# A change to a kernel

A Trainium2 kernel in raw Bass. Each change is traced through the code before it is run; then its result is given, and at the end why.

## The inputs

From the reference program:

~~~python
D_MODEL = 1024
BATCH = 1
SEQ = 256
DEPTH = 2
RET_WIDTH = D_MODEL // 2
RET_HEAD_DIM = 64
RET_HEADS = RET_WIDTH // RET_HEAD_DIM
DIFF_WIDTH = D_MODEL - RET_WIDTH
DIFF_HEAD_DIM = 64
DIFF_V_DIM = 2 * DIFF_HEAD_DIM
DIFF_HEADS = DIFF_WIDTH // DIFF_V_DIM
MIX_WIDTH = RET_WIDTH + DIFF_WIDTH
D_IN_PROJ = 4 * RET_WIDTH + 3 * DIFF_WIDTH
D_FF = -(-8 * D_MODEL // (3 * 256)) * 256
CHUNK = 128
Q_BLOCK = 128
EPS = 1e-6
MIX_WIDTH_2 = D_MODEL
GROUP_WIDTH = MIX_WIDTH_2 // 4
MIX_HEAD_DIM = 64
MIX_HEADS = MIX_WIDTH_2 // MIX_HEAD_DIM
SC_WIDTH = GROUP_WIDTH
SC_KERNEL = 3
MLA_HEADS = 4
MLA_NOPE = 64
MLA_ROPE = 32
MLA_V = GROUP_WIDTH // MLA_HEADS
MLA_Q_RANK = 256
MLA_KV_RANK = 128
ROPE_THETA = 10000.0
CF_WIDTH = GROUP_WIDTH
CF_KERNEL = 31
SWA_Q_HEADS = 4
SWA_KV_HEADS = 2
SWA_HEAD_DIM = GROUP_WIDTH // SWA_Q_HEADS
WINDOW = 128
PEER_HEADS = 8
PEER_NKEYS = 128
PEER_EXPERTS = PEER_NKEYS * PEER_NKEYS
PEER_QDIM = 256
PEER_HALF = PEER_QDIM // 2
PEER_TOPK = 16
def setup_inputs(seed=0):
    out = dict(first_inputs(seed))
    for name, value in second_inputs(seed + 1).items():
        if name != "x":
            out[name + "_2"] = value
    return out
def setup_inputs(seed=0):
    import zlib
    import numpy as np
    out = dict(_drawn_inputs(seed))
    spreads = {}
    factors = {'ret_norm_g': 3.207,
     'dq_norm_g': 3.043,
     'dk_norm_g': 2.896,
     'diff_norm_g': 2.78,
     'mla_q_norm_2': 8.0,
     'mla_kv_norm_2': 7.001,
     'cf_dw_b_2': 4.803,
     'cf_ln_g_2': 7.205,
     'cf_ln_b_2': 6.94,
     'swa_sinks_2': 8.0,
     'mix_norm_g_2': 4.957}
    for name, (base, spread) in spreads.items():
        noise = np.random.default_rng([zlib.crc32(name.encode()), seed]).standard_normal(out[name].shape)
        drawn = base * np.exp(spread * noise) if base else spread * noise
        out[name] = __import__('jax').numpy.asarray(drawn.astype(out[name].dtype))
    for name, factor in factors.items():
        out[name] = (out[name] * factor).astype(out[name].dtype)
    return out
~~~

## The kernel

This version passes the check below. Parts that the changes do not touch are left out, as marked.

~~~python
from contextlib import ExitStack
import numpy as np
import concourse.bass as bass
from concourse import mybir
F32 = mybir.dt.float32
F32R = mybir.dt.float32r
BF16 = mybir.dt.bfloat16
U32 = mybir.dt.uint32
I32 = mybir.dt.int32
ALU = mybir.AluOpType
ACT = mybir.ActivationFunctionType
AX_X = mybir.AxisListType.X
P = 128
DEPTH = 2
SEQ = 256
D = 1024
TT = SEQ // P
DT = D // P
CH = 1024
D_FF = 2816
FF_BLOCKS = D_FF // P
EPS1 = 1e-6
EPS2 = 1e-5
ALPHA = (2 * DEPTH) ** 0.25
NEG = -1e30
REPLACED = -3.0e38
PI = 3.14159250
RH = 8
DH = 4
AH = 4
QK = 96
SC_K = 3
CF_K = 31
PH = 8
NK = 128
TOP = 16
PICKS = PH * TOP
N1_MIX = 8 + 5 * 4
N1 = N1_MIX + 8 + 3 * FF_BLOCKS
N2_MIX = 13 + 4 + 1
# ... lines 41 to 47 stand in the diff
ROT = 4
EXPERTS = NK * NK
PAIR_ROW = 2 * D
BATCH = 2
UNITS = TT * PH
ROWS = UNITS * TOP
TILE_ROWS = PH * TOP
UNIT_BATCHES = TOP // BATCH
SINGLES = 4
BATCH_ROWS = [range(n, n + BATCH) for n in range(0, ROWS - SINGLES, BATCH)] + [range(n, n + 1) for n in range(ROWS - SINGLES, ROWS)]
BATCHES = len(BATCH_ROWS)
DIAGS = 8
N2_QUERY = N2_MIX + 8
# ... lines 61 to 69 stand in the diff
ROW2 = dict(ln1_g=D, ln1_b=D, ln2_g=D, ln2_b=D, cf_g=256, cf_b=256, sinks=AH, table_at=1)
# ... lines 71 to 77 stand in the diff
        out[k] = (at, at + n)
        at += n
    return out, at
class Banks:
    def __init__(self, plan):
        self.index, self.slot, self.held, self.nth, self.chunks = {}, {}, {}, {}, {}
        count, chunks, latest = {}, 0, {}
        for at, (name, who, n) in enumerate(plan):
            chunks += n
            if name is None:
                continue
            if isinstance(who, str):
                count[who] = count.get(who, 0) + 1
                self.index[name] = len(self.index)
                self.nth[name] = (who, count[who])
            else:
                self.nth[name] = who
            self.slot[name] = at % ROT
            self.held[name] = latest.get(at % ROT)
            latest[at % ROT] = name
            self.chunks[name] = chunks
def plan1():
    p = [(f"xT{i}", "dve", 0) for i in range(4)]
    p += [("qk0", "act", 8 + 2), ("qk1", "act", 2), ("qk2", "act", 2)]
    p += [("dT0", "act", 0), ("dT1", "act", 0), ("qk3", "act", 2)]
    p += [(f"sc{k}", "dve", 0) for k in range(4)]
    p += [("rv0", "act", 4), ("rv1", "act", 0), ("dT2", "act", 0), ("dT3", "act", 0), ("rg0", "act", 4), ("rg1", "act", 0)]
    p += [(f"sc{k}", "dve", 0) for k in range(4, 2 * DH)]
    p += [("S0", "dve", 0), ("S1", "dve", 0), (None, None, 0), (None, None, 0), ("S2", "dve", 2), ("S3", "dve", 0)]
    p += [("dv0", "act", 2), ("dv1", "act", 0)]
    p += [(f"S{h}", "dve", 0) for h in range(4, RH)]
    p += [("aT0", "act", 0), ("aT1", "act", 0), ("do0", ("rows", 2 * TT), 0), ("do1", ("rows", 2 * TT), 0)]
    p += [("aT2", "act", 0), ("aT3", "act", 0), (None, None, 0), (None, None, 0)]
    p += [(f"mT{i}", "dve", 0) for i in range(4)] + [(None, None, 0), (None, None, 0)]
    p += [(f"fT{i}", "dve", 8 * (i == 0)) for i in range(4)]
    return Banks(p)
def plan2():
    p = [(f"xT{i}", "dve", 0) for i in range(4)]
    p += [("cfa", "act", 2), ("cfg", "act", 2), ("m0", "act", 4), ("m1", "act", 0), ("kr", "act", 1), ("swq", "act", 2),
          ("swk", "act", 1), ("cqT", "act", 0), ("ckvT", "act", 0), ("krT", "act", 0), ("scc", "act", 2)]
    p += [(f"ws{h}", "dve", 0) for h in range(AH)]
    p += [(n, "act", 0) for n in ("uq0", "uq1", "kv0", "kv1")] + [("sch", "dve", 2), ("scb", "act", 2)]
    p += [(n, "act", 0) for n in ("wT0", "wT1", "wT2", "scn", "wT3")] + [("scr", "dve", 0)]
# ... lines 121 to 126 left out
    for h in range(1, PH):
        p += [(f"q{h}", "act", 2), (f"rs{h}", "act", 0)]
    return Banks(p)
def pair_of(c, pairs, narrow):
    return c % pairs if c < narrow else c % QUERY_PAIRS
def used_before(c, pairs, narrow):
    return c - pairs + 1 if c < narrow else c - QUERY_PAIRS + 1
def two_blocks_kernel(nc, x_in, pos_in, stream, col1, row1, col2, row2, small2, sub2, inv_in, table, out):
# ... lines 135 to 138 left out
    with ExitStack() as ctx:
# ... lines 140 to 144 left out
        raw = sb("raw", [P, max(RAW1, RAW2), CH])
        RING = max(PAIR1, PAIR2)
# ... lines 147 to 149 left out
        after = sb("after", [P, 3 * P])
        before = sb("before", [P, 3 * P])
# ... lines 152 to 183 left out
        w_hi = [w_split[:, k, :] for k in range(RING)]
        w_lo = [w_split[:, 2 * RING - 1 - k, :] for k in range(RING)]
# ... lines 186 to 267 left out
        sub_sb = carve(2 * PH, NK)
# ... lines 269 to 282 left out
        rs = carve(TT, PH, 2, NK)
# ... lines 284 to 354 left out
        w_ready = [sem(f"w_ready{i}") for i in range(max(RAW1, RAW2))]
# ... lines 356 to 361 left out
        dve_lo_ready = sem("dve_lo_ready")
        w_used = sem("w_used")
# ... lines 364 to 396 left out
        outs_read = sem("outs_read")
        cfg_ready = sem("cfg_ready")
        cfmix_ready = sem("cfmix_ready")
        rope_ready = sem("rope_ready")
        cn_ready = sem("cn_ready")
        gexp_ready = sem("gexp_ready")
        gsub_ready = sem("gsub_ready")
        picks_ready = sem("picks_ready")
        dots_ready = sem("dots_ready")
        acts_ready = sem("acts_ready")
        gates_ready = sem("gates_ready")
        acts_gated = sem("acts_gated")
        diag_ready = sem("diag_ready")
        row_used = sem("row_used")
        tile_ready = sem("tile_ready")
        last = sem("layer_last")
        banks1, banks2 = plan1(), plan2()
        assert [4 + banks1.slot[f"fT{i}"] for i in range(2)] == [FF_BANK, FF_BANK + 1]
        def bank(banks, name):
            return ps[:, 4 + banks.slot[name], :]
        def open_bank(pe, banks, name):
            if banks.held[name] is not None:
                after_emptied(pe, banks, banks.held[name])
            return bank(banks, name)
        def take_bank(eng, banks, name):
            eng.wait_ge(bank_full, banks.index[name] + 1)
            return bank(banks, name)
        def after_emptied(eng, banks, name):
            who, n = banks.nth[name]
            eng.wait_ge(emptied[who], n)
        class Steps:
            def __init__(self, eng, s):
                self.eng, self.s, self.n = eng, s, 0
            def __call__(self, ins):
                ins.then_inc(self.s, 1)
                self.n += 1
            def settle(self):
                self.eng.wait_ge(self.s, self.n)
        def enter_layer(eng, name, n):
            eng.wait_ge(opened, n)
            eng.sem_inc(entered[name], 1)
        def leave_layer(eng, name, s, n):
            eng.wait_ge(s, n)
# ... lines 440 to 446 stand in the diff
        @block.sync
        def _(sp):
            def load(c, slot):
                sp.dma_start(raw[:, slot, :], stream[c]).then_inc(w_ready[slot], 16)
            def load_layer1(base, n, slots, params):
                for dst, src in params:
                    sp.dma_start(dst, src).then_inc(par_ready, 16)
                head = slots + n % slots
                for c in range(EARLY, head):
                    if c >= slots:
                        sp.wait_ge(lo_ready, c - slots + 1)
                    load(base + c, c % slots)
                with sp.Fori(0, (n - head) // slots) as i:
                    for k in range(slots):
                        sp.wait_ge(lo_ready, i * slots + (head + k - slots + 1))
                        load(base + i * slots + (head + k), (head + k) % slots)
            def load_early(base):
                for c in range(EARLY):
                    load(base + c, c)
            def load_layer2(base, params, late):
                for c in range(EARLY, N2):
                    if c >= RAW2:
                        low_part_made(sp, c - RAW2)
                    load(base + c, c % RAW2)
                    if c == RAW2 - 1:
                        for dst, src in params:
                            sp.dma_start(dst, src).then_inc(par_ready, 16)
# ... lines 474 to 481 stand in the diff
                sp.sem_clear(range(w_ready[0].num, w_ready[-1].num + 1))
                if following is not None:
                    load_early(following)
                for s in arrived.values():
                    sp.wait_ge(s, n)
                sp.sem_inc(first, 1)
                sp.wait_ge(first, 2)
                sp.sem_clear(range(first.num, last.num + 1))
                sp.sem_inc(opened, 1)
            with nc.allow_non_contiguous_dma(reason="256 positions"):
                sp.dma_start(pos_i, pos_in.rearrange("(t p) -> p t", p=P)).then_inc(setup_in, 16)
            sp.dma_start(invf, inv_in.partition_broadcast(P)).then_inc(setup_in, 16)
            sp.dma_start(x_res[:], x_in.rearrange("(t p) d -> p t d", p=P)).then_inc(x_loaded, 16)
            load_early(0)
            sp.wait_ge(x_loaded, 16)
            sp.sem_inc(opened, 1)
            with sp.Fori(0, DEPTH) as l:
                load_layer1(l * N1, N1, RAW1, ((col1_sb[:], col1[l]), (row1_sb, row1[l].partition_broadcast(P))))
                turn(l + 1, N1, N1, l * N1 + N1)
            def store_tile(t):
                sp.wait_ge(tile_ready, t + 1)
                sp.dma_start(out[t * P:(t + 1) * P], x_res[:, t, :]).then_inc(out_done, 16)
            def layer2(l, following):
                load_layer2(l * N2 + DEPTH * N1, ((col2_sb[:], col2[l]), (row2_sb[:], row2[l].partition_broadcast(P))),
                            ((small_sb, small2[l]), (sub_sb, sub2[l])))
# ... lines 507 to 513 stand in the diff
            sp.wait_ge(out_done, 16 * TT)
        CONSTS = 4
        MASKS = 3 + 3 * AH + 4
        LAST_SUMS = 2 + 2 * TT + TT
        @block.tensor
        def _(pe):
            class Stream:
                def __init__(self, slots, narrow, made):
                    self.slots, self.narrow, self.made, self.c, self.owed, self.fresh = slots, narrow, made, 0, 0, None
                def rows(self, d):
                    if self.fresh is not None and d % 2 == 0:
                        banks, name = self.fresh
                        after_emptied(pe, banks, f"{name}{d // 2}")
                        if d == DT - 2:
                            self.fresh = None
                def take(self):
                    self.made(self.c)
                    slot = pair_of(self.c, self.slots, self.narrow)
                    self.c += 1
                    return w_hi[slot], w_lo[slot]
                def mm(self, o, lhsT, rhs, start, stop, signal=None):
                    ins = nc.tensor.matmul(o, lhsT, rhs, start=start, stop=stop)
                    if signal is not None:
                        ins.then_inc(signal, 1)
                    elif self.owed:
                        ins.then_inc(w_used, self.owed)
                        self.owed = 0
                    return ins
                def mm3(self, o, a, b, start, stop, signal=None):
                    self.mm(o, a[0], b[0], start, False)
                    self.mm(o, a[0], b[1], False, False)
                    return self.mm(o, a[1], b[0], False, stop, signal)
            def part(pair, *at):
                return tuple(x[at] for x in pair)
            hT = (hT_hi, hT_lo)
            ALL = slice(None)
            def transpose_rows(w, banks, name, src, rows, also=None):
                bs = [open_bank(pe, banks, f"{name}{i}") for i in range(4)]
                for t in range(TT):
                    if rows is not None:
                        pe.wait_ge(rows_ready, rows + t + 1)
                    if also is not None:
                        also(t)
                    for i in range(4):
# ... lines 558 to 563 left out
                        elif w.owed:
                            ins.then_inc(w_used, w.owed)
# ... lines 566 to 574 left out
            def token_group(w, outs, signal, halfway=None):
                for c in range(DT // 2):
                    if c == DT // 4 and halfway is not None:
# ... lines 578 to 587 left out
            def hidden_blocks(w, n, ups, unroll, at_bank):
                per = ups + 1
                base = w.c
                def chunk(at, i):
                    pe.wait_ge(lo_ready, i * (unroll * per) + (base + at + 1))
                    slot = (base + at) % w.slots
                    return w_hi[slot], w_lo[slot]
                def way_in(at, i, parity, owed):
                    o = ps[:, at_bank + parity, :]
                    for k in range(ups):
# ... lines 598 to 600 left out
                        for d in range(DT):
                            w.rows(d)
                            w.mm3(o[:, k * SEQ:(k + 1) * SEQ], part(ww, ALL, d), part(hT, ALL, d), d == 0, d == DT - 1,
                                  None if d < DT - 1 else hid_full if k == ups - 1 else w_used)
                def way_out(at, i, parity, u, owed, start, stop):
# ... lines 606 to 608 left out
                    for t in range(TT):
                        for c in range(2):
                            end = t == TT - 1 and c == 1
                            w.mm3(acc[2 * t + c], (hidw_hi[:, parity, t * P:(t + 1) * P], hidw_lo[:, parity, t * P:(t + 1) * P]),
                                  part(ww, ALL, slice(c * 512, (c + 1) * 512)), start, stop,
                                  out_full if stop and c == 1 else w_used if end else None)
# ... lines 615 to 629 left out
            def block1():
# ... lines 631 to 718 left out
                def mix_turned(half, ready, n):
                    at = (2 * half, 2 * half + 1)
                    bs = [open_bank(pe, B, f"mT{i}") for i in at]
                    for t in range(TT):
                        pe.wait_ge(ready, n + t + 1)
                        for i, b in zip(at, bs):
# ... lines 725 to 730 left out
                            elif w.owed:
                                ins.then_inc(w_used, w.owed)
# ... lines 733 to 753 left out
            def block2():
                B = banks2
                w = Stream(PAIR2, N2_NARROW, lambda c: low_part_made(pe, c))
# ... lines 757 to 850 left out
                def mix_transposes(name, g, n):
                    b = open_bank(pe, B, name)
                    pe.wait_ge(mixnorm_ready, n)
                    for t in range(TT):
                        for k in range(2):
                            ins = nc.tensor.transpose(b[:, k * SEQ + t * P:k * SEQ + (t + 1) * P],
                                                      mix2[:, t, (2 * g + k) * P:(2 * g + k + 1) * P], ident[:])
                            if w.owed:
                                ins.then_inc(w_used, w.owed)
# ... lines 860 to 914 left out
                def rows_turned(t, i):
                    b = open_bank(pe, B, f"hT{2 * t + i}")
                    pe.wait_ge(rows_ready, t + 1)
                    for k in range(4):
                        f = 4 * i + k
                        ins = nc.tensor.transpose(b[:, k * P:(k + 1) * P], x_res[:, t, f * P:(f + 1) * P], ident[:])
                        if w.owed:
                            ins.then_inc(w_used, w.owed)
# ... lines 923 to 979 left out
                for b in range(OPENING, BATCHES):
                    u, at = BATCH_ROWS[b][0] // TOP, BATCH_ROWS[b][0] % TOP // BATCH
                    weighted_rows(b)
                    h = u + HEADS_FIRST
                    if b == OPENING:
                        key_scores(HEADS_FIRST - 1)
                    if h < PH and at == (2 if u == 0 else 0):
                        query(h, 0)
                    if h < PH and at == (4 if u == 0 else 2):
                        query(h, 1)
                    if h < PH and at == (6 if u == 0 else 5):
# ... lines 991 to 993 left out
            for n, layer in ((1, block1), (1 + DEPTH, block2)):
                with pe.Fori(0, DEPTH) as l:
# ... lines 996 to 999 left out
        def _(pool):
# ... lines 1001 to 1032 left out
            def low_part(c, at, raws, pairs, narrow):
                pool.wait_ge(hi_ready, c + 1)
                if at >= pairs:
                    pool.wait_ge(w_used, c - at + used_before(at, pairs, narrow))
                pair = pair_of(at, pairs, narrow)
                pool.tensor_tensor(w_lo[pair], raw[:, at % raws, :], w_hi[pair].bitcast(F32),
                                   ALU.subtract).then_inc(lo_ready, 1)
            def split_layer(n, raws, pairs, pause, between):
                turn = max(raws, pairs)
                head = max(turn, pause)
                head += (n - head) % turn
                for c in range(head):
                    if c == pause:
                        between()
                    low_part(c, c, raws, pairs, n)
                if pause == head:
                    between()
                with pool.Fori(0, (n - head) // turn) as i:
                    for k in range(turn):
                        low_part(i * turn + (head + k), head + k, raws, pairs, n)
            def gains_of_gate():
                T = pool.tensor_tensor
                after_emptied(pool, banks1, "rg1")
                pool.wait_ge(par_ready, 32)
                g = row1_sb[:, slice(*r1["ret_g"])].unsqueeze(1).broadcast_to([P, RH, 64])
                for t in range(TT):
                    x = rgate[:, t, :].rearrange("p (h c) -> p h c", h=RH)
                    T(x, x, g, ALU.mult).then_inc(rgate_ready, 1)
            def rotate():
                T = pool.tensor_tensor
                step = Steps(pool, pool_step)
                def turned(x, n):
                    return x.unsqueeze(2).broadcast_to([P, TT, n, 16])
                q1, q2 = qtok[:, :, :, 64:80], qtok[:, :, :, 80:96]
                k1, k2 = krt[:, :, 0:16], krt[:, :, 16:32]
                after_emptied(pool, banks2, "krT")
                pool.wait_ge(trig_ready, 2)
                for o, x, y in ((0, k1, cos_t[:]), (1, k2, sin_t[:]), (2, k2, cos_t[:]), (3, k1, sin_t[:])):
                    step(T(k_turn[:, o], x, y, ALU.mult))
                step.settle()
                k = [turned(k_turn[:, o], AH) for o in range(4)]
                step(T(kcat[:, :, :, 64:80], k[0], k[1], ALU.subtract))
                step(T(kcat[:, :, :, 80:96], k[2], k[3], ALU.add))
                after_emptied(pool, banks2, "uq1")
                for o, x, y in ((0, q1, cos_t), (1, q2, sin_t), (2, q2, cos_t), (3, q1, sin_t)):
                    step(T(q_turn[:, o], x, turned(y[:], AH), ALU.mult))
                step.settle()
                step(T(q1, q_turn[:, 0], q_turn[:, 1], ALU.subtract))
                step(T(q2, q_turn[:, 2], q_turn[:, 3], ALU.add))
                step.settle()
                after_emptied(pool, banks2, "kv1")
                pool.sem_inc(rope_ready, 1)
            def query_low_part(h, k):
                c = N2_QUERY + 2 * h + k
                low_part(c, c, RAW2, PAIR2, N2_NARROW)
            def fetch_rows():
                for c in range(2 * HEADS_FIRST - 2):
# ... lines 1090 to 1102 stand in the diff
                        pool.wait_ge(picks_ready, u + (2 if u else 1))
                    if n == FREE_SLOTS:
                        pool.wait_ge(w_used, N2_NARROW - 2)
                    if n == ALL_SLOTS_FROM:
                        pool.wait_ge(w_used, N2)
                        after_emptied(pool, banks2, f"rs{PH - 1}")
                    if row_before(n) is not None:
                        pool.wait_ge(row_used, rows_done(row_before(n)))
                    pool.indirect_dma_start(
                        out=slots[slot_of[n]], out_offset=None, in_=table,
                        in_offset=bass.IndirectOffsetOnAxis(ap=picked[:, u, at:at + 1], axis=0)).then_inc(row_landed[slot_of[n]], 16)
            with pool.Fori(0, DEPTH) as l:
                enter_layer(pool, "pool", l + 1)
                split_layer(N1, RAW1, PAIR1, N1_MIX + 1, gains_of_gate)
                leave_layer(pool, "pool", lo_ready, N1)
# ... lines 1118 to 1127 stand in the diff
        @block.scalar
        def _(act):
            A = nc.scalar.activation
            def root(n, std, ms, scale, eps):
                if n is not None:
                    act.wait_ge(ms_ready, n)
                A(std, ms, ACT.Sqrt, bias=eps[:, 0:1], scale=scale).then_inc(std_ready, 1)
            class Split:
                def __init__(self, raws, pairs, head, narrow):
                    self.raws, self.pairs, self.head, self.narrow, self.c = raws, pairs, head, narrow, 0
                def one(self, c, i=0, step=0):
                    slot = c % self.raws
                    act.wait_ge(w_ready[slot], i * (16 * step // self.raws) + 16 * (c // self.raws + 1))
                    if c >= self.pairs:
                        act.wait_ge(w_used, i * step + used_before(c, self.pairs, self.narrow))
                    A(w_hi[pair_of(c, self.pairs, self.narrow)], raw[:, slot, :], ACT.Copy).then_inc(hi_ready, 1)
                def upto(self, n):
                    n = min(n + AHEAD, self.head)
                    for c in range(self.c, n):
                        self.one(c)
                    self.c = max(self.c, n)
            def filled(B, w, name):
                w.upto(B.chunks[name])
                return take_bank(act, B, name)
            def empty_transposed(B, w, name, scale):
                for i in range(4):
                    b = filled(B, w, f"{name}{i}")
                    if scale is None:
                        ins = A(hT_hi[:, 2 * i:2 * i + 2, :], b.rearrange("p (k t) -> p k t", k=2), ACT.Copy)
                    else:
                        for k in range(2):
                            f = 2 * i + k
                            ins = A(hT_hi[:, f, :], b[:, k * SEQ:(k + 1) * SEQ], ACT.Copy, scale=scale[:, f:f + 1])
                    ins.then_inc(xhi_ready, 1)
            def mix_high(B, w, half):
                for i in (2 * half, 2 * half + 1):
                    b = filled(B, w, f"mT{i}")
                    A(hT_hi[:, 2 * i:2 * i + 2, :], b.rearrange("p (k t) -> p k t", k=2), ACT.Copy).then_inc(xhi_ready, 1)
            def empty(B, w, name, dst, n=512, func=ACT.Copy, scale=1.0):
                b = filled(B, w, name)
                A(dst, b[:, 0:n], func, scale=scale).then_inc(emptied["act"], 1)
            def hidden(w, base, n, ups, unroll, func, at_bank):
                per = ups + 1
# ... lines 1171 to 1185 left out
            def block1():
# ... lines 1187 to 1271 left out
                w.upto(B.chunks["fT0"])
# ... lines 1273 to 1280 left out
            def block2():
                B = banks2
                w = Split(RAW2, PAIR2, N2_QUERY + AHEAD, N2_NARROW)
# ... lines 1284 to 1327 left out
                def mix_high(name, g):
                    b = scy if name is None else take_bank(act, B, name).rearrange("p (k t) -> p k t", k=2)
# ... lines 1330 to 1333 left out
                w.upto(N2_MIX - 2)
# ... lines 1335 to 1354 left out
                w.upto(N2_MIX + 1)
# ... lines 1356 to 1365 left out
                w.upto(N2_MIX + 2)
                root(2, std_l, mv[:, :, 1], 1.0, eps2)
                turned("pT", 3)
                w.one(N2_MIX + 4)
# ... lines 1370 to 1374 left out
                w.one(N2_MIX + 5)
                root(4, std_x2[:, :, 4:8], ss_x2[:, :, 4:8], 1.0 / 64, eps2)
                mix_high("mTc", CF)
                w.one(N2_MIX + 6)
                mix_high("mTm", MLA)
                w.one(N2_MIX + 7)
                root(5, std_l[:, 0:1], mv[:, 0, 1:2], 1.0, eps2)
                w.one(N2_QUERY)
                w.one(N2_QUERY + 1)
                w.one(N2_QUERY + 2)
# ... lines 1385 to 1397 left out
                w.one(N2_QUERY + 3)
                def query_high_part(h, k):
                    w.one(N2_QUERY + 2 * h + k)
# ... lines 1401 to 1441 left out
                for b in range(OPENING + 1, BATCHES):
                    u, at = BATCH_ROWS[b][0] // TOP, BATCH_ROWS[b][0] % TOP // BATCH
                    diags_of(b)
                    h = u + HEADS_FIRST
                    if b == OPENING + 1:
                        gate_exp(1)
                    if b == UNIT_BATCHES:
                        gate_exp(2)
                    if h + 1 < PH and at == (4 if u == 0 else 2):
                        query_high_part(h + 1, 0)
                    if h < PH and at == (5 if u == 0 else 4):
                        empty_query(h)
                    if h + 1 < PH and at == (6 if u == 0 else 5):
# ... lines 1455 to 1457 left out
                    if h < PH and at == 7:
                        empty_scores(h)
                    if (u, at) == (PH + 1, 3):
# ... lines 1461 to 1466 left out
            for n, layer, s, m in ((1, block1, hid_ready, FF_BLOCKS), (1 + DEPTH, block2, std_ready, 9)):
                with act.Fori(0, DEPTH) as l:
# ... lines 1469 to 1474 left out
        def _(dve):
# ... lines 1476 to 1517 left out
            class Transposed:
                def __init__(self):
                    self.n = 0
                def __call__(self, B, name, scale, some=range(4)):
                    for i in some:
# ... lines 1523 to 1525 left out
                        if scale is None:
# ... lines 1527 to 1536 left out
            def gated(i, unroll, u, base, ups, value, gate, free):
                s = u % 2
                dve.wait_ge(hid_ready, i * unroll + (u + 1))
                if free:
                    first = isinstance(i, int) and i == 0 and u < 2
                    dve.wait_ge(w_used, base + u - 1 if first else i * (unroll * (ups + 1)) + (base + (ups + 1) * (u - 1) + ups))
# ... lines 1543 to 1695 left out
                for t in range(TT):
                    added(t, 0)
                step.settle()
                for t in range(TT):
                    step(sum_of_squares(t, halves[0], ss_x[:, t:t + 1]))
                step.settle()
                step(V.tensor_scalar(eps_x, ss_x, 1.0 / D, float(EPS1), ALU.mult, ALU.add))
                step.settle()
                added(0, 1)
                step.settle()
                step(sum_of_squares(0, halves[1], ss_x[:, 0:1]))
                step.settle()
                dve.sem_inc(ms_ready, 1)
                added(1, 1)
                step.settle()
                dve.sem_inc(ms_ready, 1)
                for t in range(TT):
                    normed_rows(step, t, 6 + t)
                empty_transposed(B, "fT", col1_sb[:, DT:2 * DT])
                base = N1 - 3 * FF_BLOCKS
                up = lambda u: ps[:, FF_BANK + u, SEQ:2 * SEQ]
                for u in range(2):
                    gated(0, 2, u, base, 2, hid[:, u, :], up(u), False)
                with dve.Fori(1, FF_BLOCKS // 2) as i:
                    for u in range(2):
                        gated(i, 2, u, base, 2, hid[:, u, :], up(u), True)
                for t in range(TT):
                    dve.wait_ge(out_full, LAST_SUMS - TT + t + 1)
                    for c in range(2):
                        x = x_res[:, t, c * 512:(c + 1) * 512]
                        step(V.tensor_tensor(x, x, acc[2 * t + c], ALU.add))
                return step.n
            def block2(l):
                B = banks2
                step = Steps(dve, dve_step)
                empty_transposed = Transposed()
                par = lambda k: row2_sb[:, slice(*r2[k])]
                col = lambda k: col2_sb[:, slice(*c2[k])]
                step(V.memset(cfu[:, :, 0:CF_K - 1], 0.0))
                step(V.memset(scu[:, :, 0:SC_K - 1], 0.0))
                empty_transposed(B, "xT", None)
                dve.wait_ge(mask_ready, MASKS)
                dve.wait_ge(par_ready, 32)
# ... lines 1739 to 1746 stand in the diff
                        for c in range(2):
                            x, tap = src[:, c, k:k + SEQ], w[:, c * taps + k:c * taps + k + 1]
                            if k == 0:
                                step(V.tensor_scalar(dst[:, c, :], x, tap, 0.0 if bias is None else bias[:, c:c + 1],
                                                     ALU.mult, ALU.add))
                            else:
                                dve.wait_ge(dve_step, step.n - 1)
                                step(V.scalar_tensor_tensor(out=dst[:, c, :], in0=x, scalar=tap, in1=dst[:, c, :],
                                                            op0=ALU.mult, op1=ALU.add))
                def long_conv(a, z):
                    conv(cv, cfu, CF_K, col("cf_w"), col("cf_bias"), range(a, z))
                def biased(k):
                    h, sinks = k % AH, k < AH
                    name = f"ws{h}" if sinks else f"ms{h}"
                    b = take_bank(dve, B, name)
                    if k >= 4:
                        dve.wait_ge(bank_full, B.index[f"wT{h}"] + 1)
                    for t in range(TT):
                        n, at = (t + 1) * P, P - t * P
                        mask = window[:, h, at:at + n] if sinks else causal[:, at:at + n]
                        ins = V.tensor_tensor_reduce(out=prob2[:, k % 4, t, 0:n], in0=b[:, t * SEQ:t * SEQ + n], in1=mask,
                                                     scale=(64 if sinks else QK) ** -0.5, scalar=REPLACED,
                                                     op0=ALU.add, op1=ALU.max, accum_out=rowmax2[:, k, t:t + 1])
                    ins.then_inc(emptied["dve"], 1)
                    after_emptied(dve, B, name)
                    if sinks:
                        ins = V.tensor_scalar(negmax2[:, k, :], rowmax2[:, k, :], -1.0, nsink[:, h:h + 1], ALU.mult, ALU.min)
                    else:
                        ins = V.tensor_scalar(negmax2[:, k, :], rowmax2[:, k, :], -1.0, None, ALU.mult)
                    ins.then_inc(negmax_ready, 1)
                def mean_squares(g):
                    for t in range(TT):
                        x = mix2[:, t, g * 256:(g + 1) * 256]
                        step(V.tensor_tensor(sq3[:, t, :], x, x, ALU.mult))
                    step.settle()
                    for t in range(TT):
                        step(V.tensor_reduce(ss_x2[:, t, 4 * g:4 * g + 4], grouped(sq3[:, t, :], 4), AX_X, ALU.add))
                    step.settle()
                    dve.sem_inc(ms_ready, 1)
                def attended(sums, k, g):
                    for t in range(TT):
                        step(V.tensor_tensor(grouped(mix2[:, t, g * 256:(g + 1) * 256], AH),
                                                   grouped(sums[:, t * SEQ:(t + 1) * SEQ], AH),
# ... lines 1790 to 1806 left out
                def norm_sums(step, t, between=None):
                    for c in range(2):
                        if c and between is not None:
# ... lines 1810 to 1828 left out
                def mix_low(name, g):
                    empty_transposed.n += 1
                    dve.wait_ge(xhi_ready, empty_transposed.n)
                    for k in range(2):
                        f = 2 * g + k
                        x = scy[:, k, :] if name is None else bank(B, name)[:, k * SEQ:(k + 1) * SEQ]
                        ins = V.scalar_tensor_tensor(out=hT_lo[:, f, :], in0=x, scalar=col("mix_g")[:, f:f + 1],
                                                     in1=hT_hi[:, f, :].bitcast(F32), op0=ALU.mult, op1=ALU.subtract)
                    ins.then_inc(sc_ready if name is None else emptied["dve"], 1)
# ... lines 1838 to 1841 left out
                low_part(8)
                long_conv(4, 7)
                low_part(9)
# ... lines 1845 to 1855 left out
                low_part(10)
                low_part(11)
                long_conv(9, 11)
                low_part(12)
                low_part(13)
# ... lines 1861 to 1863 left out
                for c in range(14, 18):
                    low_part(c)
# ... lines 1866 to 1890 left out
                low_part(18)
# ... lines 1892 to 1899 left out
                low_part(19)
# ... lines 1901 to 1908 left out
                low_part(20)
                low_part(21)
# ... lines 1911 to 1932 left out
                low_part(22)
                mix_low("mTc", CF)
                low_part(23)
# ... lines 1936 to 1942 left out
                def keys_first(u):
                    t, h = u // PH, u % PH
# ... lines 1945 to 2007 left out
                    dve.wait_ge(gexp_ready, u + 1)
                    step(V.reciprocal(gsum[:, u:u + 1], gsum[:, u:u + 1]))
                    step.settle()
                    V.tensor_scalar(gate[:, u, :], gate[:, u, :], gsum[:, u:u + 1], None, ALU.mult).then_inc(gates_ready, 1)
                stages = (keys_first, keys_rest, best_first, best_rest, chosen_keys, chosen_rows)
                def dots_of(b):
                    for n in BATCH_ROWS[b]:
                        slot = slot_of[n]
                        dve.wait_ge(row_landed[slot], l * (16 * slot_uses[slot]) + 16 * (nth_use[n] + 1))
                        x = slots[slot][:, 0:D]
                        ins = V.tensor_tensor_reduce(out=x, in0=x, in1=x_res[:, n // TILE_ROWS, :], scale=1.0, scalar=0.0,
                                                     op0=ALU.mult, op1=ALU.add, accum_out=dots[:, n:n + 1])
                    ins.then_inc(dots_ready, 1)
                half = lambda c: slice(c * 512, (c + 1) * 512)
                def sums_and_means(t):
                    for c in range(2):
                        if t == TT - 1 and c == 0:
                            dve.wait_ge(row_used, rows_done(ROWS - 1))
                        else:
                            dve.wait_ge(out_full, LAST_SUMS - TT + t + 1)
                        step(V.scalar_tensor_tensor(out=ypre[:, t, half(c)], in0=x_res[:, t, half(c)], scalar=ALPHA,
                                                    in1=acc[2 * t + c], op0=ALU.mult, op1=ALU.add))
                        step.settle()
                        step(V.bn_stats(bn3[:, t, c, :], ypre[:, t, half(c)]))
                    step.settle()
                    step(V.bn_aggr(mv3[:, t, :], bn3[:, t].rearrange("p c s -> p (c s)")))
                    step.settle()
                    dve.sem_inc(ms_ready, 1)
                    step(V.scalar_tensor_tensor(out=ypre[:, t, :], in0=ypre[:, t, :], scalar=mv3[:, t, 0:1], in1=par("ln2_g"),
                                                op0=ALU.subtract, op1=ALU.mult))
                def normed(t):
                    dve.wait_ge(std_ready, 8 + t)
                    step(V.reciprocal(rstd3[:, t:t + 1], std3[:, t:t + 1]))
                    step.settle()
                    V.scalar_tensor_tensor(out=x_res[:, t, :], in0=ypre[:, t, :], scalar=rstd3[:, t:t + 1],
                                           in1=par("ln2_b"), op0=ALU.mult, op1=ALU.add).then_inc(tile_ready, 1)
                for stage in stages:
                    stage(0)
                    if stage is keys_first:
                        rows_low(1, 1)
                picking = [(u, stage) for u in range(1, UNITS) for stage in stages]
                for b in range(BATCHES):
                    u, at = BATCH_ROWS[b][0] // TOP, BATCH_ROWS[b][0] % TOP // BATCH
# ... lines 2051 to 2056 stand in the diff
                            stage(v)
                    if (u, at) == (PH, UNIT_BATCHES - 1):
                        sums_and_means(0)
                    if (u, at) == (PH + 1, UNIT_BATCHES - 1):
                        normed(0)
                assert not picking
                sums_and_means(1)
                normed(1)
                dve.wait_ge(tile_ready, TT)
                return step.n
            dve.wait_ge(const_ready, CONSTS)
            setup()
            angles()
            for n, layer in ((1, block1), (1 + DEPTH, block2)):
                with dve.Fori(0, DEPTH) as l:
                    enter_layer(dve, "dve", l + n)
                    n_steps = layer(l)
                    leave_layer(dve, "dve", dve_step, n_steps)
def _feature_chunk(w, c):
    return w[:, c:c + P].reshape(DT, P, P).transpose(1, 0, 2).reshape(P, CH)
def _token_chunks(w, c):
    x = w[:, c:c + 512].reshape(DT // 2, 2, P, 512).transpose(0, 2, 1, 3)
    return [x[i].reshape(P, CH) for i in range(DT // 2)]
def _woven(ups, downs):
    out = list(ups[0])
    for j in range(len(downs)):
        if j + 1 < len(ups):
            out += ups[j + 1]
        out.append(downs[j])
    return out
def _stream1(w_in, w_out, w_gate, w_up, w_down):
    out = _token_chunks(w_in, 2048) + _token_chunks(w_in, 2560)
    out += [_feature_chunk(w_in, c) for c in range(0, 1024, P)]
    for c in (1024, 1536, 3072):
        out += _token_chunks(w_in, c)
    halves = [_token_chunks(w_out, c) for c in (0, 512)]
    out += [halves[c][g] for gs in ((0, 1), (2, 3)) for c in range(2) for g in gs]
    out += _woven([[_feature_chunk(w_gate, f), _feature_chunk(w_up, f)] for f in range(0, D_FF, P)],
                  [w_down[f:f + P] for f in range(0, D_FF, P)])
    return out
def _stream2(w_in, w_out, w_q):
    at = dict(scb=0, scc=256, sch=512, cq=768, cfa=1184, cfg=1440, swq=1696, swk=1952, swv=2080)
    q = w_in[:, at["swq"]:at["swk"]].reshape(D, AH, 64)[:, [0, 2, 1, 3]].reshape(D, 256)
    def pair(k):
# ... lines 2101 to 2104 left out
    parts = pair("cfa") + pair("cfg") + _token_chunks(m, 0) + [kr]
    parts += [_feature_chunk(x, 0) for x in (q[:, 0:P], q[:, P:], w_in[:, at["swk"]:at["swv"]])]
    parts += pair("scc") + pair("sch") + pair("scb")
    halves = [_token_chunks(w_out, c) for c in (0, 512)]
    parts += [halves[c][g] for c, g in ((0, SC), (0, SW), (1, SC), (1, SW), (0, CF), (0, MLA), (1, CF), (1, MLA))]
    parts += [_feature_chunk(w_q, c) for c in range(0, 2 * PH * P, P)]
# ... lines 2111 to 2113 left out
def kernel(**inputs):
# ... lines 2115 to 2117 left out
    L = range(DEPTH)
    f = np.float32
    stream = np.empty((DEPTH * (N1 + N2), P, CH), a["w_in"].dtype)
    for l in L:
        for i, x in enumerate(_stream1(a["w_in"][l], a["w_out"][l], a["w_gate"][l], a["w_up"][l], a["w_down"][l])):
            stream[l * N1 + i] = x
        for i, x in enumerate(_stream2(a["w_in_2"][l], a["w_out_2"][l], a["peer_w_q_2"][l])):
            stream[DEPTH * N1 + l * N2 + i] = x
# ... lines 2126 to 2143 left out
    sub2 = a["peer_sub_keys_2"].reshape(DEPTH, 2 * PH, NK, P).transpose(0, 3, 1, 2)
    inv = (10000.0 ** (-np.arange(16, dtype=f) / f(16))).astype(f)
    table = np.concatenate([a["peer_u_2"], a["peer_v_2"]], axis=2).reshape(DEPTH * EXPERTS, PAIR_ROW)
# ... lines 2147 to 2155 left out
~~~

## The check

Each version is built for the chip and then run in the instruction-level simulator with its race detector on. The run must end, and the outputs must be finite and agree with the reference within bounds. A version can fail by a data race, a semaphore race, a deadlock, NaN or inf, wrong values, a read of memory that it has not written, or a refusal by the build. The simulator fills memory that was never written with NaN and refuses most reads of bytes that still belong to an earlier tile.

## Change 1, to the kernel above

~~~diff
--- before.py
+++ after.py
@@ -41,7 +41,6 @@
 N2 = N2_MIX + 8 + 16
 RAW1, PAIR1 = 3, 6
 RAW2, PAIR2 = 4, 4
-DVE_LOW = range(8, 24)
 SC, MLA, CF, SW = range(4)
 EARLY = 3
 AHEAD = 2
@@ -61,9 +60,9 @@
 QUERY_PAIRS = 2
 N2_NARROW = N2_QUERY + 4
 HEADS_FIRST = 3
-LOWS_AT = (10, 11)
-HEAD_LOWS_AT = (12, 14)
+DVE_LOW = (*range(8, 24), *range(N2_NARROW, N2))
 OPENING = 2
+LOW_BEHIND = (0, 1, 4, 6, *[UNIT_BATCHES * u + k for u in range(1, PH - HEADS_FIRST) for k in (1, 4)])
 SELECT_AT = {0: 1, 1: 2, 2: 2, 3: 1}
 ALL_SLOTS_FROM = 90
 ROW1 = dict(ret_g=64, dq_g=64, dk_g=64, diff_g=128, lq=128, lk=128, dec=16, lam_init=1, out_scale=1)
@@ -71,7 +70,7 @@
 COL2 = dict(sc_w=2 * SC_K, cf_w=2 * CF_K, cf_bias=2, mq_g=2, mkv_g=1, mix_g=DT)
 SMALL2 = dict(uq=2 * AH * QK, ukv=512)
 def low_parts(c):
-    return c + 1 if c < DVE_LOW.start else c + 1 - len(DVE_LOW)
+    return c + 1 - len([k for k in DVE_LOW if k <= c])
 def spans(fields):
     out, at = {}, 0
     for k, n in fields.items():
@@ -440,7 +439,7 @@
             eng.sem_inc(arrived[name], 1)
         def low_part_made(eng, c):
             if c in DVE_LOW:
-                eng.wait_ge(dve_lo_ready, c - DVE_LOW.start + 1)
+                eng.wait_ge(dve_lo_ready, DVE_LOW.index(c) + 1)
             else:
                 eng.wait_ge(lo_ready, low_parts(c))
         block = ctx.enter_context(nc.Block())
@@ -474,8 +473,10 @@
                     if c == RAW2 + N2 % RAW2 - 1:
                         for dst, src in late:
                             sp.dma_start(dst, src).then_inc(late_ready, 16)
-            def turn(n, chunks, low, following):
+            def turn(n, chunks, low, following, dve_low=None):
                 sp.wait_ge(hi_ready, chunks)
+                if dve_low is not None:
+                    sp.wait_ge(dve_lo_ready, dve_low)
                 sp.wait_ge(lo_ready, low)
                 sp.sem_inc(first, 1)
                 sp.wait_ge(first, 1)
@@ -507,7 +508,7 @@
                 if following is None:
                     for t in range(TT):
                         store_tile(t)
-                turn(l + (1 + DEPTH), N2, low_parts(N2 - 1), following)
+                turn(l + (1 + DEPTH), N2, low_parts(N2 - 1), following, len(DVE_LOW))
             with sp.Fori(0, DEPTH - 1) as l:
                 layer2(l, l * N2 + (DEPTH * N1 + N2))
             layer2(DEPTH - 1, None)
@@ -1090,13 +1091,6 @@
                     query_low_part(c // 2, c % 2)
                 for n in range(ROWS):
                     u, at = n // TOP, n % TOP
-                    h = u + HEADS_FIRST
-                    if h < PH and at == (HEAD_LOWS_AT[0] if u == 0 else 0):
-                        query_low_part(h, 0)
-                    if h < PH and at == (HEAD_LOWS_AT[1] if u == 0 else 4):
-                        query_low_part(h, 1)
-                    if n in LOWS_AT:
-                        query_low_part(HEADS_FIRST - 1, LOWS_AT.index(n))
                     if u == 0 and at == TOP // 2:
                         pool.wait_ge(picks_ready, 2)
                     elif at == 0:
@@ -1118,10 +1112,10 @@
             second_constants()
             with pool.Fori(0, DEPTH) as l:
                 enter_layer(pool, "pool", l + (1 + DEPTH))
-                for c in range(DVE_LOW.start):
+                for c in range(DVE_LOW[0]):
                     low_part(c, c, RAW2, PAIR2, N2_NARROW)
                 rotate()
-                for c in range(DVE_LOW.stop, N2_QUERY):
+                for c in range(N2_MIX + 6, N2_QUERY):
                     low_part(c, c, RAW2, PAIR2, N2_NARROW)
                 fetch_rows()
                 leave_layer(pool, "pool", lo_ready, low_parts(N2 - 1))
@@ -1739,8 +1733,9 @@
                 step(V.tensor_scalar(nsink, par("sinks"), -1.0, None, ALU.mult))
                 def low_part(c):
                     dve.wait_ge(hi_ready, c + 1)
-                    dve.wait_ge(w_used, c - PAIR2 + 1)
-                    V.tensor_tensor(w_lo[c % PAIR2], raw[:, c % RAW2, :], w_hi[c % PAIR2].bitcast(F32),
+                    pair = pair_of(c, PAIR2, N2_NARROW)
+                    dve.wait_ge(w_used, used_before(c, PAIR2, N2_NARROW))
+                    V.tensor_tensor(w_lo[pair], raw[:, c % RAW2, :], w_hi[pair].bitcast(F32),
                                     ALU.subtract).then_inc(dve_lo_ready, 1)
                 def conv(dst, src, taps, w, bias, some):
                     for k in some:
@@ -2051,6 +2046,8 @@
                     if at == 0:
                         gates_of(u)
                     dots_of(b)
+                    if b in LOW_BEHIND:
+                        low_part(N2_NARROW + LOW_BEHIND.index(b))
                     for _ in range(SELECT_AT.get(b, 1 if b < 2 * UNIT_BATCHES or 1 <= at <= len(stages) else 0)):
                         if picking:
                             v, stage = picking.pop(0)
~~~

### Trace

1. Hunks in order.
   - `DVE_LOW` changes from `range(8, 24)` to a tuple of 8..23 plus `N2_NARROW..N2-1`.
   - `LOWS_AT` and `HEAD_LOWS_AT` go; `LOW_BEHIND` arrives.
   - `low_parts` becomes a count.
   - `low_part_made` uses `DVE_LOW.index`.
   - `turn` gains a wait on `dve_lo_ready`, and layer 2 passes `len(DVE_LOW)`.
   - `fetch_rows` loses three Pool calls that wrote `w_lo` and raised `lo_ready`.
   - Pool's ranges become `DVE_LOW[0]` and `N2_MIX + 6`.
   - DVE `low_part` takes `pair_of` and `used_before`.
   - The DVE batch loop calls `low_part(N2_NARROW + ...)`.

2. Constants. `N2_MIX` = 18, `N2_QUERY` = 26, `N2_NARROW` = 30, `N2` = 42. `DVE_LOW` has 16 + 12 = 28 entries. `UNIT_BATCHES` = 8, and u runs 1..4, so `LOW_BEHIND` = 0, 1, 4, 6, 9, 12, 17, 20, 25, 28, 33, 36. That is 12 entries for chunks 30..41, all below `BATCHES` = 130. Each chunk is made once.

3. Does Pool's count match? Pool makes 0..7, then 24 and 25, then in `fetch_rows` `range(2 * HEADS_FIRST - 2)`, which is 26..29. That is 14 increments. `low_parts(41)` = 42 - 28 = 14, so `leave_layer(pool, "pool", lo_ready, ...)` and `turn` are met. For c = 24, `low_parts` = 9, and Pool's ninth increment is chunk 24. For DVE, chunk 30 has index 16 and waits for 17, the seventeenth increment; chunk 41 waits for 28.

4. Buffers of `low_part(30)`: raw slot 30 % 4 = 2, pair 0, `w_used` >= 29, so chunk 28, the last user of pair 0, is finished. Chunk 31: pair 1, `w_used` >= 30, chunk 29. Chunk 41: pair 1, `w_used` >= 40, chunk 39. ACT writes `w_hi` through the same `pair_of`, so DVE reads the right pair. For c = 8..23 both expressions reduce to the old c - 3 and c % 4. The operands are the same kinds and shapes DVE already used, 128 partitions from SBUF; legality is unchanged.

5. Can the loader overwrite raw early? `load_layer2` runs `low_part_made(sp, c - RAW2)`. Chunk 34 into slot 2 waits `dve_lo_ready` >= 17, after DVE has read chunk 30. DVE had waited `hi_ready`, so the ACT read is covered too. At the end `load_early(following)` reuses slots 0..2, last holding chunks 40, 41 and 38; the new `sp.wait_ge(dve_lo_ready, dve_low)` of 28 stands ahead of it.

6. Semaphore clear: `sem_clear(range(first.num, last.num + 1))` follows the `arrived` waits. The DVE arrival waits only for `dve_step`, which does not cover `dve_lo_ready`; the added wait for 28 does. The increments come from one engine, so no other source can satisfy a wait. Layer 1 leaves `dve_low` at None, and its printed streams use `lo_ready`.

7. Waits removed from Pool in `fetch_rows`: `hi_ready` and `w_used` 29..40. Could a gather now enter memory still in use? Pairs 2 and 3 are last used by chunks 26 and 27, covered by `pool.wait_ge(w_used, N2_NARROW - 2)` = 28. Pairs 0 and 1, and raw, live to chunk 41; `ALL_SLOTS_FROM` = 90 waits `w_used` >= 42. PE reached that only after `dve_lo_ready` >= 28, so the DVE reads and writes are transitively ordered. The slot list itself is left out.

8. Deadlock, opening. DVE b = 0 does `dots_of(0)`, then chunk 30, then `keys_first(1)`, which needs the scores of head 1. Could those scores depend on a low part made later? The plan puts `rs1` before `q2`, and `take_bank` counts `bank_full` in plan order. So `rs1` must fill before query(2, 1) ends; at most chunk 30 can precede it, and DVE makes that first. Chunk 31 follows at b = 1.
   ACT's high parts 30..33 fall in left-out lines. The printed loop places high parts of h + 1 around `empty_query(h)` and before `empty_scores(h)`. If the opening follows that order, 30 and 31 precede the emptying of `rs1`, which DVE already needed at b = 0. This cannot be fully confirmed.

9. Trips for head 3. PE at b = 2 runs `weighted_rows(2)`, `key_scores(2)`, then query(3, 0), which needs chunk 32, made at DVE b = 4 ahead of the stage in that batch. Under `SELECT_AT` unit 1 finishes by b = 3, and `keys_first(2)` at b = 4 needs `rs2`, whose key scores PE issues before query(3, 0). ACT b = 4 wants chunk 34, `w_used` >= 33, that is chunk 32 consumed; DVE b = 4 needs nothing from ACT b = 4. Query(3, 1) at PE b = 4 takes chunk 33 from DVE b = 6, where ACT may be held at b = 5 for `q3`. DVE through b = 6 needs landed rows 0..13, earlier scores, ACT's high parts through 33 and chunk 31 used (`w_used` >= 32). No ring.

10. Middle and last trips, as (chunk: ACT high, DVE low, PE use).
    - 34: 4, 9, 8
    - 35: 6, 12, 10
    - 36: 10, 17, 16
    - 37: 13, 20, 18
    - 38: 18, 25, 24
    - 39: 21, 28, 26
    - 40: 26, 33, 32
    - 41: 29, 36, 34

    Heads' second high parts sit at the printed condition `at == (6 if u == 0 else 5)`, though its body is left out. ACT's high 36 at b = 10 needs chunk 34 used, hence DVE b = 9; high 38 at 18 needs DVE 17; high 39 at 21 needs DVE 20; high 41 at 29 needs DVE 28. Each DVE index is below the ACT index. `empty_query(4)` at ACT b = 12 needs DVE 12, where the low part follows `dots_of(12)` and wants only ACT 6. `empty_query(7)` at 36 needs DVE 36: the same.

11. Row slots. The largest lead is DVE at b = 12 (rows 24, 25) while PE has used rows to 21 and waits in b = 10. Four slots suffice for the gathers to proceed. Of `w_split`'s 12 chunks, pairs 0 and 1 keep four, leaving eight, room for four 2048-wide rows before counting other storage. The former Pool stalls before rows 12 and 14 disappear, which only helps. `picks_ready` for row 16 is 3, given by unit 1's stages at b <= 3.

12. Selection: unit 3 starts at b = 10 and needs `rs3`, ACT b = 7; unit 4 at b = 17, `rs4` at ACT b = 15; unit 5 at b = 25, ACT b = 23. PE's key scores fall at b = 6, 13, 21, after the second query's low part at DVE 6, 12, 20. These precede the consuming stages.

13. Weighing. Counts, pairs, reuse and the clear close on printed lines. The riskiest new access is DVE reading raw for chunks 38, 40 and 41 against the next layer's early loads, closed by `sp.wait_ge(dve_lo_ready, dve_low)`. The remaining doubt is a ring in the unseen ACT opening, which would be a deadlock. The forecast is a pass.

Verdict before the run: it passes the check (chance of passing: 84 in 100).

### Result

The version passed the check. It also gave the right result on a Trainium2 chip.

## Why change 1 passed

A near version failed with a data race:

~~~text
RaceCondition: Single-core race (core 0)
READ(raw) without proper synchronization with prior op WRITE(raw) that updates w_ready0 to 16, but this READ only waited on w_ready0 >= 0 since its last clear or decrement (1264 increments before that are not counted). The prior op is SDMA packets on HWDGE queue of SP (qSPDynamicHW) engines 0,1,2,3,4,5,6,7,8,9,10,11,12,13,14,15 (#257 on engine 0).
Prior Instruction I-249 :  SP DMACopy out=[dt.float32@raw_set:[[4096, 128], [1, 1024]]] in=[dt.float32@in_stream_set+32243712:[[1024, 128], [1, 1024]]] queue=qSPDynamicHW mode=Copy oob_is_err=True cce_op=AluOpType.bypass single_packet=False ant_dge_precooked=True  update:S[w_ready0]+=16
[cut]
~~~

From that version to this one:

~~~diff
--- before.py
+++ after.py
@@ -474,6 +474,8 @@
                         for dst, src in late:
                             sp.dma_start(dst, src).then_inc(late_ready, 16)
-            def turn(n, chunks, low, following):
+            def turn(n, chunks, low, following, dve_low=None):
                 sp.wait_ge(hi_ready, chunks)
+                if dve_low is not None:
+                    sp.wait_ge(dve_lo_ready, dve_low)
                 sp.wait_ge(lo_ready, low)
                 sp.sem_inc(first, 1)
@@ -507,5 +509,5 @@
                     for t in range(TT):
                         store_tile(t)
-                turn(l + (1 + DEPTH), N2, low_parts(N2 - 1), following)
+                turn(l + (1 + DEPTH), N2, low_parts(N2 - 1), following, len(DVE_LOW))
             with sp.Fori(0, DEPTH - 1) as l:
                 layer2(l, l * N2 + (DEPTH * N1 + N2))
~~~

The weakest place is the layer turn. `load_early(following)` refills raw slots 0, 1 and 2, which last held chunks 40, 41 and 38, after `sem_clear` has wiped the `w_ready` counts.

Before the change Pool made those low parts, so `sp.wait_ge(lo_ready, low)` with `low_parts(41)` = 26 covered the reads. Now DVE makes them and `lo_ready` stops at 14. ACT's last high part, 41, comes at its batch 29, while DVE makes low parts 40 and 41 at batches 33 and 36. So `hi_ready` = 42 does not cover them either.

`sp.wait_ge(dve_lo_ready, dve_low)` with 28 closes this: the 28th increment comes with chunk 41.

The near version lacks that wait. Its message names the write: offset 32243712 / 131072 = 246 = 2·102 + 42, chunk 0 of the second layer-2 pass, into slot 0. The 1264 uncounted increments are 79 loads: 34 + 34 + 11. The unsynchronized read is likely DVE's low part of chunk 40; the cut message does not name it.

The deciding rule comes from the code and the message: a read must be finished before its slot is reloaded.

The trace in hindsight. The forecast was right. Step 5 decided it: it found the early loads into the slots of chunks 40, 41 and 38 and the wait of 28 ahead of them. Step 6 is wrong that the DVE arrival leaves `dve_lo_ready` uncovered. Before it, `dots_of` waits for row 90, which Pool gathers only after `w_used` reaches 42, and PE takes chunk 41 only after the 28th increment. The wait of 28 is needed for the early loads, not for that later clear. Step 8 rested on left-out ACT opening lines for high parts 30 to 33, step 10 on a left-out body for the second high parts, and step 11 on a left-out slot list. The passing run settles the doubt about a ring in the ACT opening for this build, and the chip run also ended with the right result.

To carry over. When work moves from one engine to another, check every wait that used the old engine's counter as proof that a buffer was read, above all the wait before a semaphore clear and an early reload.
